# A change to a kernel

A Trainium2 kernel in Tile. Each change is traced through the code before it is run; then its result is given, and at the end why.

## The inputs

From the reference program:

~~~python
D_MODEL = 1024
BATCH = 1
SEQ = 256
DEPTH = 1
SSD_EXPAND = 2
D_INNER = SSD_EXPAND * D_MODEL
SSD_HEAD_DIM = 64
SSD_HEADS = D_INNER // SSD_HEAD_DIM
SSD_GROUPS = 4
SSD_HEADS_PER_GROUP = SSD_HEADS // SSD_GROUPS
SSD_STATE = 128
SSD_CONV = 4
SSD_CHUNK = 128
SSD_CONV_DIM = D_INNER + 2 * SSD_GROUPS * SSD_STATE
MLA_HEADS = 16
MLA_Q_LORA = 256
MLA_KV_LORA = 128
MLA_NOPE = 64
MLA_ROPE = 32
MLA_QK_DIM = MLA_NOPE + MLA_ROPE
MLA_V_DIM = 64
MLA_WIDTH = MLA_HEADS * MLA_V_DIM
ROPE_THETA = 10000.0
ATTN_Q_BLOCK = 128
D_FF = 2816
FFN_CONV = 3
NORM_EPS = 1e-6
OFF_Z = D_INNER
OFF_XBC = OFF_Z + SSD_CONV_DIM
OFF_DT = OFF_XBC + SSD_HEADS
OFF_QA = OFF_DT + MLA_Q_LORA
OFF_KVA = OFF_QA + MLA_KV_LORA
OFF_KR = OFF_KVA + MLA_ROPE
IN_COLS = OFF_KR + 2 * D_MODEL
HEAD_DIM = 64
NEG = -1e30
NSA_HEADS = 12
NSA_KV_GROUPS = 3
NSA_HPG = NSA_HEADS // NSA_KV_GROUPS
CMP_BLOCK = 32
CMP_STRIDE = 16
CMP_HIDDEN = 256
SLC_BLOCK = 64
SLC_TOPK = 16
WIN_SIZE = 512
SLC_Q_BLOCK = 64
def setup_inputs(seed=0):
    out = dict(first_inputs(seed))
    for name, value in second_inputs(seed + 1).items():
        if name != "x":
            out[name + "_2"] = value
    return out
def setup_inputs(seed=0):
    import zlib
    import numpy as np
    out = dict(_drawn_inputs(seed))
    spreads = {}
    factors = {'norm_mix_g': 2.873,
     'conv_ssd_b': 3.523,
     'ssd_norm_g': 4.988,
     'q_a_norm_g': 8.0,
     'kv_a_norm_g': 8.0,
     'q_norm_g': 8.0,
     'k_norm_g': 8.0,
     'gate_b': 8.0,
     'norm_ffn_g': 3.823,
     'conv_ffn_b': 3.987,
     'norm1_g_2': 8.0,
     'q_norm_a_2': 8.0,
     'k_norm_cmp_2': 33.671,
     'k_norm_slc_2': 8.0,
     'k_norm_win_2': 8.0,
     'cmp_k_pos_2': 7.266,
     'q_norm_b_2': 8.0,
     'k_norm_b_2': 8.0,
     'norm2_g_2': 11.682,
     'd_skip': 3.253,
     'cmp_v_pos_2': 8.0}
    for name, (base, spread) in spreads.items():
        noise = np.random.default_rng([zlib.crc32(name.encode()), seed]).standard_normal(out[name].shape)
        drawn = base * np.exp(spread * noise) if base else spread * noise
        out[name] = __import__('jax').numpy.asarray(drawn.astype(out[name].dtype))
    for name, factor in factors.items():
        out[name] = (out[name] * factor).astype(out[name].dtype)
    return out
~~~

## The kernel

This version passes the check below. Parts that the changes do not touch are left out, as marked.

~~~python
import heapq
import math
from contextlib import contextmanager
import concourse.bass as bass
import concourse.tile as tile
from concourse import bacc
from concourse import mybir
F32 = mybir.dt.float32
F32R = mybir.dt.float32r
BF = mybir.dt.bfloat16
I32 = mybir.dt.int32
AF = mybir.ActivationFunctionType
OP = mybir.AluOpType
AX = mybir.AxisListType
P = 128
T = 256
NTT = 2
D = 1024
EPS = 1e-6
NEG = -1e30
D_FF = 2816
NFF = D_FF // P
C_GELU = math.sqrt(2.0 / math.pi)
O_Z, O_XBC, O_A, O_GT = 0, 2048, 5120, 5568
Q2, KC2, KS2, KW2, QB2, KB2, VB2, GA2, GB2 = 0, 768, 1152, 1536, 1956, 2724, 3492, 4260, 5284
NARENA = 53
WRAW = 3
WHL = 5
WRANK = -1000
WOFF = -2000
PASSES = 3
def _np():
    import numpy as np
    return np
def _blk(w, kts, cols):
    np = _np()
    return np.concatenate([w[k * P:(k + 1) * P, c0:c0 + n] for k in kts for c0, n in cols], axis=1)
def _tiles(w, ms, kts, c0=0):
    np = _np()
    return np.concatenate([w[k * P:(k + 1) * P, c0 + m * P:c0 + (m + 1) * P] for m in ms for k in kts], axis=1)
XBC_PAIRS = []
# ... lines 42 to 46 left out
def _weights():
    out = []
    def add(key, width, src, fn):
        out.append((key, width, src, fn))
# ... lines 51 to 58 left out
    for g in range(4):
        for i in range(3 * g, 3 * g + 3):
            add(("xbc", i), 2048, "w_in", lambda w, pr=XBC_PAIRS[i]: _tiles(w, pr, range(8), O_XBC))
        for i in range(2):
            add(("z", g, i), 2048, "w_in", lambda w, g=g, i=i: _blk(w, range(4 * i, 4 * i + 4), [(O_Z + 512 * g, 512)]))
# ... lines 64 to 74 left out
    for n in range(2):
        for i in range(6):
            ks = range(4 * i, min(4 * i + 4, NFF))
            add(("dn", n, i), 512 * len(ks), "w_down", lambda w, n=n, ks=ks: _blk(w, ks, [(512 * n, 512)]))
    for nm, c0, n in A2_CHUNKS:
        for i in range(2):
# ... lines 81 to 99 left out
def _woff():
    off, o = {}, 0
    for key, width, _, _ in _weights():
        off[key] = (o, width)
        o += P * width
    return off, o
def _cut(key, w):
    return 768 if key[0] == "mla" else w // 2
def _cols(v):
    return v.reshape(-1, P).T
def _rows(v):
    np = _np()
    return np.broadcast_to(v.reshape(1, -1), (P, v.size))
def _rope_tab(pos, dim):
    np = _np()
    half = dim // 2
    inv = (np.float32(1.0) / (np.float32(10000.0) ** (np.arange(0, dim, 2, dtype=np.float32) / np.float32(dim)))).astype(np.float32)
    ang = np.asarray(pos, np.float32)[:, None] * inv[None, :]
    c, s = np.cos(ang).astype(np.float32), np.sin(ang).astype(np.float32)
    return np.concatenate([c, c], 1), np.concatenate([s, s], 1)
def _tok(a):
    return a.reshape(NTT, P, -1).transpose(1, 0, 2).reshape(P, -1)
def _consts():
    np = _np()
    c = []
    def add(key, width, fn):
        c.append((key, width, fn))
    def vec(key, src, n):
        add(key, n, lambda i, src=src: _cols(i[src][0]))
    def row(key, src, n):
        add(key, n, lambda i, src=src: _rows(i[src][0]))
# ... lines 131 to 145 left out
    p = np.arange(P)
    add("tri", P, lambda i: (p[:, None] <= p[None, :]).astype(np.float32))
    causal = np.where(p[:, None] >= p[None, :], 0.0, NEG).astype(np.float32)
    add("mcaus", P, lambda i: causal)
    add("mseg", P, lambda i: np.ascontiguousarray(causal.T))
    vec("conv_b", "conv_ssd_b", 24)
    for j in range(4):
# ... lines 153 to 168 left out
    ce, se = _rope_tab(np.tile(np.concatenate([cend, cend]), 4), 64)
# ... lines 170 to 180 left out
        q = np.arange(qt * P, qt * P + P)[:, None]
        k = np.arange((qt + 1) * P)[None, :]
        m = [np.where((q >= k) & ((q - k) % d == 0) & (q - k <= w), 0.0, NEG).astype(np.float32) for w, d in dil]
        add(("mdil", qt), 3 * P * (qt + 1), lambda i, m=m: np.concatenate(m, 1))
    return c
C_EARLY = "ident"
def _coff():
    off, o, early = {}, 0, None
    for key, width, _ in _consts():
        off[key] = (o, width)
        o += width
        if key == C_EARLY:
            early = o
    return off, o, early
@contextmanager
def _pools(tc):
    with tc.tile_pool(name="consts", bufs=1) as c, tc.tile_pool(name="wts", bufs=1) as w, \
            tc.tile_pool(name="arena", bufs=1) as a, tc.tile_pool(name="small", bufs=1) as s, \
            tc.tile_pool(name="psum", bufs=1, space=bass.MemoryType.PSUM) as p:
        yield dict(consts=c, wts=w, arena=a, small=s, psum=p)
class _Noted(Exception):
    pass
def _net(tc, x_in, wts, cst, out, dbg=None):
    plan = _Plan()
    nd = bacc.Bacc("TRN2", target_bir_lowering=False, num_devices=1)
    aps = [x_in, wts, cst, out] + list((dbg or {}).values())
    dry = [nd.dram_tensor(a.name, a.shape, F32, kind="ExternalInput" if i < 3 else "ExternalOutput").ap() for i, a in enumerate(aps)]
    try:
        with tile.TileContext(nd) as td, _pools(td) as plan.pools:
            _body(plan, *dry[:4], dict(zip(dbg or {}, dry[4:])))
            raise _Noted
    except _Noted:
        pass
    plan.make()
    nc = tc.nc
    with _pools(tc) as pools, tc.manual_schedule():
        plan.replay(dict(V=nc.vector, A=nc.scalar, PE=nc.tensor, S=nc.sync), pools,
                    {d.tensor.name: a for d, a in zip(dry, aps)})
def _body(plan, x_in, wts, cst, out, dbg):
    woff, _ = _woff()
    coff, ncst, nearly = _coff()
    V, A, PE = _Eng(plan, "V"), _Eng(plan, "A"), _Eng(plan, "PE")
    DQ = _Eng(plan, "D", "S")
    def show(name, ap):
        if name in dbg:
            DQ.dma_start(dbg[name], ap)
    def a2(name, dtype=F32):
        return plan.tile("arena", [P, 512], dtype, name, "a", NARENA)
    def small(name, n, dtype=F32):
        return plan.tile("small", [P, n], dtype, name, "s%d" % (32 if n <= 32 else 64), 40 if n <= 32 else 8)
    def ps_acc(name):
        return plan.tile("psum", [P, 512], F32, name, "acc", 3)
    def ps_s(name):
        t = plan.tile("psum", [P, 512], F32, name, "g", 5)
        plan.whole.add(t.tensor.name)
        return t
    def ps_tr(name):
        return plan.tile("psum", [P, 512], F32, name, "g", 5)
    def ps_o(name):
        return plan.tile("psum", [P, 512], F32, name, "g", 5)
    def rank(name, c=0):
        a, b = RANK[name]
        plan.rank = a + b * c
    def need(key):
        o, w = woff[key]
        src = wts[o:o + P * w].rearrange("(p n) -> p n", p=P)
        cut = _cut(key, w)
        parts = []
        plan.block = key
        for a, b in ((0, cut), (cut, w)):
            raw = plan.tile("wts", [P, 1024], F32, "wraw", "wraw", WRAW)
            DQ.dma_start(raw[:, :b - a], src[:, a:b])
            hi = plan.tile("wts", [P, 1024], F32R, "whi", "whi", WHL)
            lo = plan.tile("wts", [P, 1024], F32R, "wlo", "wlo", WHL)
            A.activation(hi[:, :b - a], raw[:, :b - a], AF.Copy)
            V.tensor_tensor(lo[:, :b - a], raw[:, :b - a], hi[:, :b - a], op=OP.subtract)
            parts.append((a, hi, lo))
        plan.block = None
        return parts
    def wsl(w, o, n):
        a, hi, lo = w[1] if o >= w[1][0] else w[0]
        return hi[:, o - a:o - a + n], lo[:, o - a:o - a + n]
    xt = plan.tile("consts", [P, NTT, D], F32, "xres")
    plan.rank = WRANK - 1
    for tt in range(NTT):
        DQ.dma_start(xt[:, tt, :], x_in[tt * P:(tt + 1) * P, :])
    nkeep = coff[("mdil", 0)][0]
    call = plan.tile("consts", [P, nkeep], F32, "call")
    DQ.dma_start(call[:, :nearly], cst[:, :nearly])
    plan.rank = 0
    DQ.dma_start(call[:, nearly:], cst[:, nearly:nkeep])
    def C(key):
        o, n = coff[key]
        return call[:, o:o + n]
    ident = C("ident")
    identb = plan.tile("consts", [P, P], BF, "identb")
    V.tensor_copy(identb, ident)
    identr = plan.tile("consts", [P, 32], F32R, "identr")
    V.tensor_copy(identr, ident[:, :32])
    mcaus = plan.tile("consts", [P, 2, P], BF, "mcaus")
    V.tensor_copy(mcaus, C("mcaus")[:, None, :].to_broadcast([P, 2, P]))
    mseg = plan.tile("consts", [P, 2, P], BF, "mseg")
    V.tensor_copy(mseg, C("mseg")[:, None, :].to_broadcast([P, 2, P]))
    ones = plan.tile("consts", [P, P], F32, "ones")
    V.memset(ones, 1.0)
    def rsqrt_(m, n, p=P):
        ti = small("nti", n, I32)
        y = small("ny", n)
        t = small("nt", n)
        V.tensor_scalar(ti[:p], m[:p].bitcast(I32), 1, None, op0=OP.logical_shift_right)
        V.tensor_scalar(y[:p].bitcast(I32), ti[:p], -1.0, 1597463007.0, op0=OP.mult, op1=OP.add)
        for _ in range(3):
            V.tensor_tensor(t[:p], y[:p], y[:p], op=OP.mult)
            V.scalar_tensor_tensor(t[:p], t[:p], -0.5, m[:p], op0=OP.mult, op1=OP.mult)
            V.scalar_tensor_tensor(y[:p], t[:p], 1.5, y[:p], op0=OP.add, op1=OP.mult)
        return y
    def meps(ss, n, scale, p=P):
        m = small("nm", n)
        V.tensor_scalar(m[:p], ss, scale, EPS, op0=OP.mult, op1=OP.add)
        return m
    def copy(out_, in_, scale=None):
        plan.copy(out_, in_, scale)
    def split(dst, ps, scale=None):
        hi, lo = dst
        if scale is None:
            A.activation(hi, ps, AF.Copy)
            V.tensor_tensor(lo, ps, hi, op=OP.subtract)
        else:
            A.activation(hi, ps, AF.Identity, scale=scale)
            V.scalar_tensor_tensor(lo, ps, scale, hi, op0=OP.mult, op1=OP.subtract)
    def hl(name, n, tag="a"):
        out_ = []
        for i in range(n):
            h = a2(name + "h", F32R)
            l = a2(name + "l", F32R)
            out_.append((h.rearrange("p (a b) -> p a b", a=2), l.rearrange("p (a b) -> p a b", a=2)))
        return out_
    def norm_T(x, gain, name):
        plan.rank, back = WRANK - 1, plan.rank
        xn = []
        for tt in range(NTT):
# ... lines 322 to 332 left out
        for i in range(4):
# ... lines 334 to 338 left out
            for j in range(2):
                k = 2 * i + j
                split((res[i][0][:, j], res[i][1][:, j]), ps[:, j], gain[:, k:k + 1])
        plan.rank = back
        return res
    def mmA(ps, act, tt, k0, nk, w, n, woffs, start, stop):
        for k in range(nk):
            hi, lo = act[(k0 + k) // 2]
            s = slice(tt * P, (tt + 1) * P)
            xh, xl = hi[:, (k0 + k) % 2, s], lo[:, (k0 + k) % 2, s]
            wh, wl = wsl(w, woffs(k), n)
            PE.matmul(ps, xh, wh, start=start and k == 0, stop=False)
            PE.matmul(ps, xh, wl, start=False, stop=False)
            PE.matmul(ps, xl, wh, start=False, stop=stop and k == nk - 1)
    def mmB(ps, act, w, nk, woffs, k0=0):
        for k in range(nk):
            hi, lo = act[(k0 + k) // 2]
            xh, xl = hi[:, (k0 + k) % 2], lo[:, (k0 + k) % 2]
            wh, wl = wsl(w, woffs(k), P)
            PE.matmul(ps, wh, xh, start=k == 0, stop=False)
            PE.matmul(ps, wh, xl, start=False, stop=False)
            PE.matmul(ps, wl, xh, start=False, stop=k == nk - 1)
    def chunkA(keys, act, n, kper):
        ps = [ps_acc("pa") for _ in range(NTT)]
        nb = len(keys)
        for b, key in enumerate(keys):
            w = need(key)
            nk = woff[key][1] // n
            for tt in range(NTT):
                mmA(ps[tt][:, :n], act, tt, b * kper, nk, w, n, lambda k: k * n, b == 0, b == nb - 1)
        return ps
    def pairB(key, act, nk=8):
        ps = ps_acc("pb").rearrange("p (a b) -> p a b", a=2)
        w = need(key)
        for m in range(2):
            mmB(ps[:, m], act, w, nk, lambda k: (m * nk + k) * P)
        return ps
    def bc(ap, shape):
        return ap.to_broadcast(list(shape))
    x1 = block1(locals())
    if x1 is not None:
        block2(locals(), x1)
ENGS = ("PE", "A", "V", "D")
LAT = {(a, b): v for a, r in (("PE", (0.0, 197.0, 196.0, 900.0)), ("A", (225.0, 143.0, 142.0, 150.0)),
                              ("V", (210.0, 165.0, 127.0, 150.0)), ("D", (250.0, 210.0, 210.0, 0.0))) for b, v in zip(ENGS, r)}
WTAGS = ("wraw", "whi", "wlo")
class _Plan:
    def __init__(self):
        self.ops, self.hist, self.slot, self.bufs = [], {}, {}, {}
        self.rank, self.block, self.base = 0, None, None
        self.whole, self.made, self.calls, self.pools = set(), {}, [], None
    def tile(self, pool, shape, dtype, name, tag=None, bufs=None):
        kw = dict(name=name) if tag is None else dict(name=name, tag=tag, bufs=bufs)
        t = self.pools[pool].tile(shape, dtype, **kw)
        self.made[t.tensor.name] = (pool, shape, dtype, kw)
        if tag is not None:
            self.slot[t.tensor.name] = tag
            self.bufs[tag] = bufs
        return t
    def copy(self, out, in_, scale):
        if scale is None:
            two = [("A", "activation", (out, in_, AF.Copy), {}), ("V", "tensor_copy", (out, in_), {})]
        else:
            two = [("A", "activation", (out, in_, AF.Identity), dict(scale=scale)),
                   ("V", "tensor_scalar", (out, in_, scale, None), dict(op0=OP.mult))]
        self.calls.append(two)
        self.note(*two[0], other=two[1])
    @staticmethod
    def _box(ap):
        (ps, pn), free = ap.ap[0], ap.ap[1:]
        p0, f0 = divmod(ap.offset, ps) if ps else (0, ap.offset)
        return p0, p0 + pn, f0, f0 + 1 + sum(abs(s) * (n - 1) for s, n in free)
    @staticmethod
    def _cost(eng, op, outs, ins):
        n = max(a.free_size() for a in outs[:1] + ins)
        ptr = sum(1 for a in ins if a.free_size() == 1) if n > 1 else 0
        psum = any(a.space == bass.MemoryType.PSUM for a in ins)
        if eng == "D":
            return max(150.0, 1.422 * n)
        if eng == "PE":
            n = outs[0].free_size()
            if op == "transpose":
                return max(n / 1.2, 107.0) + 2.5
            return (2 * max(n / 1.2, 107.0) if ins[0].dtype == F32 else max(n / 2.4, 107.0)) + 2.5
        if eng == "A":
            return 0.833 * n + (51.0 if psum else 93.0) + 93.0 * (ptr + len(outs) - 1)
        fast = op in ("tensor_scalar", "tensor_copy", "memset") and not psum
        return (0.52 if fast else 1.042) * n + 68.0 + 61.0 * ptr
    def note(self, eng, op, args, kw, other=None):
        aps = [a for a in list(args) + list(kw.values()) if hasattr(a, "tensor")]
        outs = [args[0]]
        if kw.get("accum_out") is not None:
            outs.append(kw["accum_out"])
        ins = [a for a in aps if all(a is not o for o in outs)]
        i = len(self.ops)
        deps, tiles = set(), {}
        acc = [(a, False) for a in ins if a.tensor.name in self.hist or a.tensor.name in self.slot] + [(a, True) for a in outs]
        for a, wr in acc:
            t = a.tensor.name
            bank = a.space == bass.MemoryType.PSUM
            tiles[t] = tiles.get(t, False) or wr
            b = self._box(a)
            for j, bj, wj in self.hist.get(t, ()):
                if j != i and (wr or wj):
                    whole = bank and (self.ops[j][0] != eng or wr and wj)
                    if whole or (b[0] < bj[1] and bj[0] < b[1] and b[2] < bj[3] and bj[2] < b[3]):
                        deps.add(j)
        for a, wr in acc:
            t, b = a.tensor.name, self._box(a)
            h = self.hist.setdefault(t, [])
            if wr:
                h[:] = [e for e in h if not (e[0] in deps and e[2] and b[0] <= e[1][0] and e[1][1] <= b[1] and b[2] <= e[1][2] and e[1][3] <= b[3])]
            h.append((i, b, wr))
        if not deps and self.base is not None and self.block is None:
            deps.add(self.base)
        who = {eng: self._cost(eng, op, outs, ins)}
        if other is not None:
            who[other[0]] = self._cost(other[0], other[1], outs, ins)
        self.ops.append((eng, who, self.rank, deps, list(tiles), self.block))
    def replay(self, engines, pools, drams):
        real = dict(drams)
        def swap(a):
            if not hasattr(a, "tensor"):
                return a
            t = a.tensor.name
            if t not in real:
                pool, shape, dtype, kw = self.made[t]
                real[t] = pools[pool].tile(shape, dtype, **kw)
            r = bass.AP(tensor=real[t].tensor, offset=a.offset, ap=a.ap)
            return r if r.dtype == a.dtype else r.bitcast(a.dtype)
        for i in sorted(range(len(self.ops)), key=lambda i: self.at[i]):
            eng, op, args, kw = self.calls[i][0 if self.on[i] == self.ops[i][0] else 1]
            getattr(engines[eng], op)(*[swap(a) for a in args], **{k: swap(a) for k, a in kw.items()})
    def make(self):
        ops = self.ops
        n = len(ops)
        succ = [[] for _ in range(n)]
        for i, op in enumerate(ops):
# ... lines 477 to 484 left out
        for i, op in enumerate(ops):
            for t in op[4]:
                if t in self.whole and t not in shut:
                    if op[0] == "PE":
                        lead.setdefault(t, []).append(i)
                    else:
                        shut.add(t)
        for t, g in lead.items():
            ext = {j for i in g for j in ops[i][3]} - set(g)
            outer[t] = len(ext)
            for j in ext:
                opens.setdefault(j, []).append(t)
# ... lines 497 to 499 left out
        for _ in range(PASSES):
            first = {}
            for i, op in enumerate(ops):
                if op[5] is None:
                    for j in op[3]:
                        if ops[j][5] is not None:
                            first[ops[j][5]] = min(first.get(ops[j][5], 1e12), start[i])
            seq = {k: r for r, k in enumerate(sorted(first, key=lambda k: first[k]))}
            total, start, on = self._run(graph, seq)
            if best is None or total < best[0]:
                best = (total, start, on)
        self.total, self.start, self.on = best
# ... lines 512 to 514 left out
    def _run(self, graph, seq):
        ops, slot = self.ops, self.slot
        n = len(ops)
        succ, uses, outer, opens = graph[0], dict(graph[1]), dict(graph[2]), graph[3]
        free_w = seq is None
        if free_w:
            prio = [(op[2], i) for i, op in enumerate(ops)]
        else:
            cons = {}
            for op in ops:
                if op[5] is None:
                    for j in op[3]:
                        k = ops[j][5]
                        if k is not None:
                            cons[k] = min(cons.get(k, 1e9), op[2])
            prio = [(op[2], i) if op[5] is None else (max(WRANK, cons[op[5]] + WOFF) + 0.001 * seq[op[5]], i) for i, op in enumerate(ops)]
        left = [len(op[3]) for op in ops]
        est = [0.0] * n
        avail = dict(self.bufs)
        held = set()
        ready = {e: [] for e in ENGS}
# ... lines 536 to 538 left out
        start, on = [None] * n, [None] * n
        events = [(0.0, 0, i) for i in range(n) if not left[i]]
        done = 0
        while done < n:
            if not events:
                raise RuntimeError("no instruction can go on: %s" % [k for k, v in avail.items() if v == 0])
            now = events[0][0]
            while events and events[0][0] <= now:
# ... lines 547 to 550 left out
                elif kind == 2:
                    for t in opens.get(i, ()):
                        outer[t] -= 1
                        if not outer[t]:
                            for e, pr in parked.pop(t, ()):
                                heapq.heappush(ready[e], pr)
                    for t in ops[i][4]:
                        if t in uses:
                            uses[t] -= 1
                            if not uses[t] and t in held:
                                held.discard(t)
                                k = slot[t]
                                avail[k] += 1
                                for e, pr in parked.pop(k, ()):
                                    heapq.heappush(ready[e], pr)
            for e in ENGS:
                if clock[e] > now:
# ... lines 568 to 570 left out
                while q:
                    pr = heapq.heappop(q)
                    j = pr[1]
                    if start[j] is not None:
                        continue
                    new = [] if free_w and ops[j][5] is not None else [
                        t for t in ops[j][4] if t in slot and t not in held and not (free_w and slot[t] in WTAGS)]
                    stop = None
                    for t in new:
                        if outer.get(t):
                            stop = t
                    if stop is None and new:
                        for k in {slot[t] for t in new}:
                            if avail[k] < sum(slot[t] == k for t in new):
                                stop = k
                    if stop is None:
                        i = j
                        break
                    parked.setdefault(stop, []).append((e, pr))
                if i is None:
                    continue
                for t in new:
# ... lines 593 to 595 left out
                done += 1
                if free_w and ops[i][5] is not None:
                    end = fin = now
                elif e == "D":
# ... lines 600 to 608 left out
                for j in succ[i]:
                    t = fin + (min(LAT[e, x] for x in ops[j][1]) if end > now else 0.0)
                    if t > est[j]:
                        est[j] = t
                    left[j] -= 1
                    if not left[j]:
                        heapq.heappush(events, (est[j], 0, j))
        return max(clock.values()), start, on
class _Eng:
    def __init__(self, plan, eng, queue=None):
        self._p, self._k, self._q = plan, eng, queue or eng
    def __getattr__(self, op):
        def call(*args, **kw):
            self._p.calls.append([(self._q, op, args, kw)])
            self._p.note(self._k, op, args, kw)
        return call
class _NS:
    def __init__(self, d):
        self.__dict__.update(d)
def _rope(V, dst, src, tc_, ts_, H, half, ta, tb):
    p = src.shape[0]
    dd = 2 * half
    V.tensor_tensor(ta, src, tc_[:, None, :].to_broadcast([p, H, dd]), op=OP.mult)
    V.tensor_tensor(tb, src, ts_[:, None, :].to_broadcast([p, H, dd]), op=OP.mult)
    V.tensor_tensor(dst[:, :, :half], ta[:, :, :half], tb[:, :, half:], op=OP.subtract)
    V.tensor_tensor(dst[:, :, half:], ta[:, :, half:], tb[:, :, :half], op=OP.add)
RANK = {"mla": (1, 1.0), "ssd": (1.5, 1.0), "proj": (1.6, 1.0), "sp": (3.5, 1.0), "mp": (10, 0), "gate": (20, 0),
        "mix": (30, 0), "in2": (40, 0), "cmp": (41, 0), "nsa": (42, 1.0), "in3": (50, 0), "dil": (52, 0),
        "gate2": (60, 0), "mix2": (70, 0), "ffn2": (80, 0)}
def block1(env):
    S = _NS(env)
    V, A, PE, C, a2, small = S.V, S.A, S.PE, S.C, S.a2, S.small
    ps_s, ps_tr, ps_o, show = S.ps_s, S.ps_tr, S.ps_o, S.show
    xt, ident, identb = S.xt, S.ident, S.identb
    cb = S.plan.tile("consts", [P, 16], F32, "gateb2")
    gs2 = S.plan.tile("consts", [P, 16], F32, "gssd2")
    hb = S.plan.tile("consts", [P, 32], F32, "dskip2")
    na = S.plan.tile("consts", [P, 32], F32, "negA")
    tq = [S.plan.tile("consts", [P, NTT, 32], F32, "ropet%d" % i) for i in range(4)]
    def early():
        for j, nm in enumerate(("q", "k")):
            for i, tb in enumerate(("cos32", "sin32")):
                V.tensor_tensor(tq[2 * j + i], C(tb).rearrange("p (t d) -> p t d", t=NTT),
                                C("gr96" + nm)[:, None, 64:].to_broadcast([P, NTT, 32]), op=OP.mult)
    def early2():
        V.tensor_scalar(cb, C("gate_b"), 0.5, None, op0=OP.mult)
        V.tensor_scalar(gs2, C("g_ssd"), 0.5, None, op0=OP.mult)
        V.tensor_scalar(hb, C("d_skip"), 0.5, None, op0=OP.mult)
        A.activation(na, C("a_log"), AF.Exp)
        V.tensor_scalar(na, na, -1.0, None, op0=OP.mult)
    hT = S.norm_T(xt, C("g_mix"), "hT")
    early()
    early2()
    dth = S.plan.tile("consts", [P, 64], F32, "dth")
    dthv = dth.rearrange("p (t h) -> p t h", t=NTT)
    acum = S.plan.tile("consts", [P, 64], F32, "acum")
    nacum = S.plan.tile("consts", [P, 64], F32, "nacum")
    dte = S.plan.tile("consts", [P, 32], F32, "dte")
    ea = S.plan.tile("consts", [P, 32], F32, "ea")
    aTh = S.plan.tile("consts", [32, 256], F32R, "aTh")
    aTl = S.plan.tile("consts", [32, 256], F32R, "aTl")
    qkv, lat, krvs, quarters, used = [], [], [], [], []
    ymT = []
    proj, done, tg, mixA, yacc, ysT = {}, [], {}, [], [], []
    def mla_in():
        qkv.extend(a2("qkv") for _ in range(NTT))
        ps = S.chunkA([("a0", 0), ("a0", 1)], hT, 448, 4)
        for tt in range(NTT):
            S.copy(qkv[tt][:, :448], ps[tt][:, :448])
        m4 = small("m4", 4)
        krss = small("krss", 2)
        junk = a2("junk")
        for tt in range(NTT):
            for j, (c0, n) in enumerate(((32, 256), (288, 128))):
                ss = small("ss1", 1)
                A.activation(junk[:, :n], qkv[tt][:, c0:c0 + n], AF.Square, accum_out=ss)
                V.tensor_scalar(m4[:, 2 * tt + j:2 * tt + j + 1], ss, 1.0 / n, EPS, op0=OP.mult, op1=OP.add)
            A.activation(junk[:, :32], qkv[tt][:, 416:448], AF.Square, accum_out=krss[:, tt:tt + 1])
        r4 = S.rsqrt_(m4, 4)
# ... lines 688 to 709 left out
    def mla_quarter(c):
# ... lines 711 to 717 left out
        for tt in range(NTT):
            psq = S.ps_acc("pq")
            S.mmA(psq[:, :384], lat, tt, 0, 2, wq, 384, lambda kk: kk * 384, True, True)
            jk = a2("jk")
            S.copy(q[tt][:, :384], psq[:, :384])
            A.activation(jk[:, :384], psq[:, :384], AF.Square)
            V.tensor_reduce(stv[:, tt, 0], jk[:, :384].rearrange("p (h d) -> p h d", h=4), AX.X, OP.add)
        for tt in range(NTT):
            psk = S.ps_acc("pk")
            S.mmA(psk, lat, tt, 2, 1, wq, 512, lambda kk: 768, True, True)
            jk = a2("jk")
            A.activation(jk[:, :256], psk[:, :256], AF.Square)
# ... lines 730 to 747 left out
    def mla_attn(c):
# ... lines 749 to 751 left out
        for hp in range(2):
# ... lines 753 to 765 left out
            for i in range(2):
                h = 2 * hp + i
                s = ps_s("psS")
                PE.matmul(s[:, 0:128], qT[:96, i, 0:128], kT[:96, i, 0:128], start=True, stop=False)
                PE.matmul(s[:, 0:128], identb, S.mcaus[:, 0], start=False, stop=True)
                PE.matmul(s[:, 128:384], qT[:96, i, 128:256], kT[:96, i, :], start=True, stop=False)
                PE.matmul(s[:, 256:384], identb, S.mcaus[:, 0], start=False, stop=True)
                mx = small("mx", 2)
                V.tensor_reduce(mx[:, 0:1], s[:, 0:128], AX.X, OP.max)
                V.tensor_reduce(mx[:, 1:2], s[:, 128:384], AX.X, OP.max)
                nb = small("nb", 2)
                V.scalar_tensor_tensor(nb, mx, -1.0, sclq[:, h], op0=OP.mult, op1=OP.mult)
                pr = a2("prob")
                A.activation(pr[:, 0:128], s[:, 0:128], AF.Exp, bias=nb[:, 0:1], scale=sclq[:, h, 0:1],
                             accum_out=den[:, 0, i:i + 1])
                A.activation(pr[:, 128:384], s[:, 128:384], AF.Exp, bias=nb[:, 1:2], scale=sclq[:, h, 1:2],
                             accum_out=den[:, 1, i:i + 1])
                pt = ps_tr("trp")
                for j in range(3):
                    PE.transpose(pt[:, j * P:(j + 1) * P], pr[:, j * P:(j + 1) * P], ident)
                pT = a2("probT")
                S.copy(pT[:, :384], pt[:, :384])
                vs = slice(h * 64, h * 64 + 64)
                PE.matmul(po[:, 0, i], pT[:, 0:128], v[:, 0, vs], start=True, stop=True)
                PE.matmul(po[:, 1, i], pT[:, 128:256], v[:, 0, vs], start=True, stop=False)
                PE.matmul(po[:, 1, i], pT[:, 256:384], v[:, 1, vs], start=False, stop=True)
            rd = small("rd", 4)
            V.reciprocal(rd, den.rearrange("p t h -> p (t h)"))
# ... lines 794 to 805 left out
    def mla_out():
        for i in range(4):
            ps = S.pairB(("mp", i), ymT)
            t = a2("mixA").rearrange("p (a b) -> p a b", a=2)
            S.copy(t, ps)
            mixA.append(t)
    def decays():
# ... lines 813 to 819 left out
        A.activation(e, xx, AF.Abs)
        A.activation(e, e, AF.Exp, scale=-1.0)
        u = small("spu", 64)
        V.tensor_scalar(u, e, 2.0, None, op0=OP.add)
        V.reciprocal(u, u)
        V.tensor_tensor(e, e, u, op=OP.mult)
        V.tensor_tensor(u, e, e, op=OP.mult)
        acc = small("spa", 64)
        V.tensor_scalar(acc, u, 2.0 / 17, 2.0 / 15, op0=OP.mult, op1=OP.add)
        for n in (13, 11, 9, 7, 5, 3, 1):
            V.tensor_tensor(acc, acc, u, op=OP.mult)
            V.tensor_scalar(acc, acc, 2.0 / n, None, op0=OP.add)
        V.tensor_tensor(acc, acc, e, op=OP.mult)
        V.scalar_tensor_tensor(dt, xx, 0.0, acc, op0=OP.max, op1=OP.add)
        show("dt", dt)
        V.tensor_scalar(dth, dt, 0.5, None, op0=OP.mult)
        dA = small("dA", 64)
        V.tensor_tensor(dA.rearrange("p (t h) -> p t h", t=NTT), dtv, na[:, None, :].to_broadcast([P, NTT, 32]), op=OP.mult)
        pc = ps_s("pcum")
        PE.matmul(pc[:, 0:64], C("tri"), dA, start=True, stop=True)
        PE.matmul(pc[:, 64:128], S.ones, dA, start=True, stop=True)
        S.copy(acum, pc[:, 0:64])
        V.tensor_scalar(nacum, pc[:, 0:64], -1.0, None, op0=OP.mult)
        V.tensor_tensor(dte, pc[:, 64:96], acum[:, 0:32], op=OP.subtract)
        A.activation(dte, dte, AF.Exp)
        V.tensor_scalar(dte, dte, 0.5, None, op0=OP.mult)
        A.activation(ea, acum[:, 32:64], AF.Exp)
        V.tensor_scalar(ea, ea, 0.5, None, op0=OP.mult)
        pa = ps_tr("tra")
        for ck in range(2):
            PE.transpose(pa[:32, ck * P:(ck + 1) * P], acum[:, ck * 32:(ck + 1) * 32], ident)
        S.copy(aTh, pa[:32, :256])
        V.tensor_tensor(aTl, pa[:32, :256], aTh, op=OP.subtract)
    def gate(i):
        ps = S.pairB(("gt", i), hT)
        t = a2("tg").rearrange("p (a b) -> p a b", a=2)
        for m in range(2):
            A.activation(t[:, m], ps[:, m], AF.Tanh, scale=0.5, bias=cb[:, 2 * i + m:2 * i + m + 1])
        tg[i] = t
    def ssd_in(g):
        cv = {}
        for i in range(3 * g, 3 * g + 3):
            ps = S.pairB(("xbc", i), hT)
            tp = a2("cv").rearrange("p (a b) -> p a b", a=2)
            for m in range(2):
                ch = XBC_PAIRS[i][m]
                t = tp[:, m]
                A.activation(t, ps[:, m], AF.Identity, scale=C(("conv_w", 3))[:, ch:ch + 1], bias=C("conv_b")[:, ch:ch + 1])
                for j in range(3):
                    d = 3 - j
                    V.scalar_tensor_tensor(t[:, d:], ps[:, m, :T - d], C(("conv_w", j))[:, ch:ch + 1], t[:, d:],
                                           op0=OP.mult, op1=OP.add)
                cv[ch] = t
            th = a2("cvt").rearrange("p (a b) -> p a b", a=2)
            A.activation(th, tp, AF.Tanh, scale=0.5)
            V.scalar_tensor_tensor(tp, th, 1.0, tp, op0=OP.add, op1=OP.mult)
        if g == 0:
            show("B0", cv[16])
        zz = [a2("zz") for _ in range(NTT)]
        psz = S.chunkA([("z", g, 0), ("z", g, 1)], hT, 512, 4)
        for tt in range(NTT):
            th = a2("zt")
            A.activation(th, psz[tt], AF.Tanh, scale=0.5)
            V.scalar_tensor_tensor(zz[tt], th, 1.0, psz[tt], op0=OP.add, op1=OP.mult)
        proj[g] = (cv, zz)
    def ssd(g):
        cv, zz = proj.pop(g)
        Bt, Ct = cv[16 + g], cv[20 + g]
        pb = ps_s("psc")
        for ck in range(2):
            PE.matmul(pb[:, ck * P:(ck + 1) * P], Bt[:, ck * P:(ck + 1) * P], Ct[:, ck * P:(ck + 1) * P], start=True, stop=True)
        PE.transpose(pb[:, 256:384], Bt[:, 0:128], ident)
        sc = a2("sc")
        A.activation(sc[:, :256], pb[:, :256], AF.Copy, scale=0.25)
        S.copy(sc[:, 256:384], pb[:, 256:384])
        xd = []
        xD = []
        for tt in range(NTT):
            px = ps_tr("trx")
            for j in range(4):
                PE.transpose(px[:, j * P:(j + 1) * P], cv[4 * g + j][:, tt * P:(tt + 1) * P], ident)
            pxv = px.rearrange("p (h d) -> p h d", h=8)
            xd_ = a2("xdt")
            V.tensor_tensor(xd_.rearrange("p (h d) -> p h d", h=8), pxv,
                            dthv[:, tt, 8 * g:8 * g + 8][:, :, None].to_broadcast([P, 8, 64]), op=OP.mult)
            xD_ = a2("xsD")
            V.tensor_tensor(xD_.rearrange("p (h d) -> p h d", h=8), pxv,
                            hb[:, 8 * g:8 * g + 8][:, :, None].to_broadcast([P, 8, 64]), op=OP.mult)
            xd.append(xd_)
            xD.append(xD_)
        xe = a2("xdte")
        V.tensor_tensor(xe.rearrange("p (h d) -> p h d", h=8), xd[0].rearrange("p (h d) -> p h d", h=8),
                        dte[:, 8 * g:8 * g + 8][:, :, None].to_broadcast([P, 8, 64]), op=OP.mult)
        pst = ps_s("pst")
        PE.matmul(pst, sc[:, 256:384], xe, start=True, stop=True)
        stt_ = a2("state")
        S.copy(stt_, pst)
        MT = []
        for hh in range(4):
            dec = a2("dec").rearrange("p (i a b) -> p i a b", i=2, a=2)
            for i in range(2):
                h = 8 * g + 2 * hh + i
                pr = ps_s("prow")
                oh = S.identr[:32, h:h + 1].to_broadcast([32, P])
                PE.matmul(pr[:, :256], oh, aTh, start=True, stop=False)
                PE.matmul(pr[:, :256], oh, aTl, start=False, stop=False)
                PE.matmul(pr[:, :256], identb, S.mseg.rearrange("p a b -> p (a b)"), start=False, stop=True)
                for ck in range(2):
                    A.activation(dec[:, i, ck, :], pr[:, ck * P:(ck + 1) * P], AF.Exp,
                                 bias=nacum[:, ck * 32 + h:ck * 32 + h + 1])
            dv = dec.rearrange("p i a b -> p i (a b)")
            V.tensor_tensor(dv, dv, sc[:, None, :256].to_broadcast([P, 2, 256]), op=OP.mult)
            MT.append(dec)
        yg = []
        for ck in range(2):
            py = ps_o("py")
            for i in range(8):
                PE.matmul(py[:, i * 64:(i + 1) * 64], MT[i // 2][:, i % 2, ck, :], xd[ck][:, i * 64:(i + 1) * 64],
                          start=True, stop=True)
            y = a2("y")
            V.tensor_tensor(y, py, xD[ck], op=OP.add)
            if ck == 1:
                pf = ps_s("pyoff")
                PE.matmul(pf, Ct[:, 128:256], stt_, start=True, stop=True)
                tf = a2("yoff")
                V.tensor_tensor(tf.rearrange("p (h d) -> p h d", h=8), pf.rearrange("p (h d) -> p h d", h=8),
                                ea[:, 8 * g:8 * g + 8][:, :, None].to_broadcast([P, 8, 64]), op=OP.mult)
                V.tensor_tensor(y, y, tf, op=OP.add)
            if g == 0:
                show("yssd%d" % ck, y)
            V.tensor_tensor(y, y, zz[ck], op=OP.mult)
            jk = a2("jy")
            ss = small("ssy", 1)
# ... lines 953 to 967 left out
    def ssd_out(g):
        for i in range(2):
            w = S.need(("sp", g, i))
            for j in range(2):
# ... lines 972 to 979 left out
                else:
                    V.tensor_tensor(yacc[p_], ps, yacc[p_], op=OP.add)
    rk = S.rank
    rk("mla")
    mla_in()
# ... lines 985 to 1006 left out
        V.scalar_tensor_tensor(yacc[i], tg[i], 1.0, yacc[i], op0=OP.add, op1=OP.mult)
        V.tensor_tensor(yacc[i], yacc[i], mixA[i], op=OP.add)
# ... lines 1009 to 1020 left out
    for i in range(NFF):
        ps = S.pairB(("up", i), hT)
        ts = []
        for m in range(2):
            ch = i + m * NFF
            t = a2("fcv")[:, :T]
            A.activation(t, ps[:, m], AF.Identity, scale=C(("fconv_w", 2))[:, ch:ch + 1], bias=C("fconv_b")[:, ch:ch + 1])
            for j in range(2):
                d = 2 - j
# ... lines 1030 to 1034 left out
        V.tensor_tensor(sg, sg, ts[1], op=OP.mult)
# ... lines 1036 to 1038 left out
    x2 = xt
    S.plan.base = len(S.plan.ops) - 1
    for n in range(2):
        ps = S.chunkA([("dn", n, i) for i in range(6)], uT, 512, 4)
# ... lines 1043 to 1047 left out
def block2(env, x2):
    S = _NS(env)
    V, A, PE, C, a2, small = S.V, S.A, S.PE, S.C, S.a2, S.small
    ps_s, ps_tr, ps_o, show = S.ps_s, S.ps_tr, S.ps_o, S.show
    ident, identb = S.ident, S.identb
    def rtab(nm, cos, sin, nt):
        res = []
        for i, t in enumerate((cos, sin)):
            r = S.plan.tile("consts", [P, nt, 64], F32, "rt%s%d" % (nm, i))
            V.tensor_tensor(r, C(t).rearrange("p (t d) -> p t d", t=nt), C("gr_" + nm)[:, None, :].to_broadcast([P, nt, 64]),
                            op=OP.mult)
            res.append(r)
        return res
# ... lines 1061 to 1063 left out
    for qt in range(2):
        m = S.plan.tile("consts", [P, 3, P * (qt + 1)], BF, "mdil%d" % qt)
        o, n = S.coff[("mdil", qt)]
        for c in range(qt + 1):
            st = a2("mstage")
            S.DQ.dma_start(st[:, :384], S.cst[:, o + 384 * c:o + 384 * c + 384])
            S.copy(m.rearrange("p a b -> p (a b)")[:, 384 * c:384 * c + 384], st[:, :384])
        mdil.append(m)
    S.rank("in2")
    hT = S.norm_T(x2, C("g_n1"), "hT")
    def chunk(nm, n):
        return S.chunkA([(nm, 0), (nm, 1)], hT, n, 4)
    def sumsq(src, dst, nh):
        jk = a2("jk")
        A.activation(jk[:, :nh * 64], src, AF.Square)
        V.tensor_reduce(dst, jk[:, :nh * 64].rearrange("p (h d) -> p h d", h=nh), AX.X, OP.add)
    def rope_ps(dst, src, tab, tt, nh):
        ra = a2("ra")[:, :nh * 64].rearrange("p (h d) -> p h d", h=nh)
        rb = a2("rb")[:, :nh * 64].rearrange("p (h d) -> p h d", h=nh)
        _rope(V, dst, src, tab[0][:, tt], tab[1][:, tt], nh, 32, ra, rb)
    def h64(ap):
        return ap.rearrange("p (h d) -> p h d", d=64)
    ps = chunk("kc", 384)
# ... lines 1087 to 1105 left out
    gv = S.plan.tile("arena", [P, NTT, 12, 3], F32, "gv")
# ... lines 1107 to 1148 left out
    def transposed(rot):
        res = []
        for j0 in (0, 2):
            nj = min(2, 3 - j0)
            pt = ps_tr("trq2").rearrange("p (a b) -> p a b", a=2)
            for j in range(nj):
                for tt in range(NTT):
                    PE.transpose(pt[:, j, tt * P:(tt + 1) * P], rot[tt][:, (j0 + j) * P:(j0 + j + 1) * P], ident)
            t = a2("qT2").rearrange("p (a b) -> p a b", a=2)
            S.copy(t[:, :nj], pt[:, :nj])
            res += [t[:, j] for j in range(nj)]
        return res
    sclA = S.plan.tile("arena", [P, 12, NTT], F32, "sclA")
# ... lines 1162 to 1189 left out
    V.tensor_scalar(hs, hs, 0.044715, 1.0, op0=OP.mult, op1=OP.add)
    V.tensor_tensor(hs, hs, hx, op=OP.mult)
    A.activation(hs, hs, AF.Tanh, scale=2.0 * C_GELU)
    V.scalar_tensor_tensor(hx, hs, 1.0, hx, op0=OP.add, op1=OP.mult)
# ... lines 1194 to 1197 left out
    hk = S.plan.tile("arena", [P, 2, 3, 32], F32, "hk")
# ... lines 1199 to 1229 left out
    kbd = S.plan.tile("arena", [P, 3, 2, 16], F32, "kbd")
# ... lines 1231 to 1240 left out
    sc = a2("scmp")[:, :384]
# ... lines 1242 to 1325 left out
    sclB = S.plan.tile("arena", [P, 12, NTT], F32, "sclB")
    qbT, kbT, vb = [], [], [[None, None], [None, None]]
    sclK = S.plan.tile("arena", [P, 12, NTT], F32, "sclK")
# ... lines 1329 to 1412 left out
        A.activation(t, ps, AF.Tanh, scale=0.5)
# ... lines 1414 to 1419 left out
        V.scalar_tensor_tensor(t, tg[i], 1.0, ps, op0=OP.add, op1=OP.mult)
# ... lines 1421 to 1429 left out
        V.tensor_tensor(t, t, mixA[i], op=OP.add)
# ... lines 1431 to 1446 left out
        V.tensor_tensor(t, r, r, op=OP.mult)
# ... lines 1448 to 1459 left out
    wts = np.empty(total, np.float32)
# ... lines 1461 to 1468 left out
def kernel(**inputs):
# ... lines 1470 to 1475 left out
    args = [nc.dram_tensor(n, a.shape, _mybir.dt.from_np(a.dtype), kind="ExternalInput").ap() for n, a in arrays.items()]
    args.append(nc.dram_tensor("out_0_dram", (1, T, D), _mybir.dt.float32, kind="ExternalOutput").ap())
# ... lines 1478 to 1482 left out
~~~

## The check

Each version is built for the chip and then run in the instruction-level simulator with its race detector on. The run must end, and the outputs must be finite and agree with the reference within bounds. A version can fail by a data race, a semaphore race, a deadlock, NaN or inf, wrong values, a read of memory that it has not written, or a refusal by the build. The simulator fills memory that was never written with NaN and refuses most reads of bytes that still belong to an earlier tile. Tile gives a tile its slot at its first write; tiles of one tag take their slots in the order in which the code first writes them, while other ready work may be reordered; a deadlock over slots is found when the kernel is built.

## Change 1, to the kernel above

~~~diff
--- before.py
+++ after.py
@@ -196,8 +196,9 @@
 def _pools(tc):
     with tc.tile_pool(name="consts", bufs=1) as c, tc.tile_pool(name="wts", bufs=1) as w, \
             tc.tile_pool(name="arena", bufs=1) as a, tc.tile_pool(name="small", bufs=1) as s, \
-            tc.tile_pool(name="psum", bufs=1, space=bass.MemoryType.PSUM) as p:
-        yield dict(consts=c, wts=w, arena=a, small=s, psum=p)
+            tc.tile_pool(name="psum", bufs=1, space=bass.MemoryType.PSUM) as p, \
+            tc.tile_pool(name="dram", bufs=1, space=bass.MemoryType.DRAM) as d:
+        yield dict(consts=c, wts=w, arena=a, small=s, psum=p, dram=d)
 class _Noted(Exception):
     pass
 def _net(tc, x_in, wts, cst, out, dbg=None):
@@ -385,7 +386,7 @@
 class _Plan:
     def __init__(self):
         self.ops, self.hist, self.slot, self.bufs = [], {}, {}, {}
-        self.rank, self.block, self.base = 0, None, None
+        self.rank, self.block, self.base, self.hold = 0, None, None, None
         self.whole, self.made, self.calls, self.pools = set(), {}, [], None
     def tile(self, pool, shape, dtype, name, tag=None, bufs=None):
         kw = dict(name=name) if tag is None else dict(name=name, tag=tag, bufs=bufs)
@@ -405,6 +406,8 @@
         self.note(*two[0], other=two[1])
     @staticmethod
     def _box(ap):
+        if ap.space == bass.MemoryType.DRAM:
+            return 0, 1, 0, 1
         (ps, pn), free = ap.ap[0], ap.ap[1:]
         p0, f0 = divmod(ap.offset, ps) if ps else (0, ap.offset)
         return p0, p0 + pn, f0, f0 + 1 + sum(abs(s) * (n - 1) for s, n in free)
@@ -449,6 +452,8 @@
             if wr:
                 h[:] = [e for e in h if not (e[0] in deps and e[2] and b[0] <= e[1][0] and e[1][1] <= b[1] and b[2] <= e[1][2] and e[1][3] <= b[3])]
             h.append((i, b, wr))
+        if self.hold is not None:
+            deps.add(self.hold)
         if not deps and self.base is not None and self.block is None:
             deps.add(self.base)
         who = {eng: self._cost(eng, op, outs, ins)}
@@ -665,8 +670,8 @@
     nacum = S.plan.tile("consts", [P, 64], F32, "nacum")
     dte = S.plan.tile("consts", [P, 32], F32, "dte")
     ea = S.plan.tile("consts", [P, 32], F32, "ea")
-    aTh = S.plan.tile("consts", [32, 256], F32R, "aTh")
-    aTl = S.plan.tile("consts", [32, 256], F32R, "aTl")
+    aT = S.plan.tile("consts", [32, 256], F32, "aT")
+    aD = S.plan.tile("dram", [32, 256], F32, "aD")
     qkv, lat, krvs, quarters, used = [], [], [], [], []
     ymT = []
     proj, done, tg, mixA, yacc, ysT = {}, [], {}, [], [], []
@@ -848,8 +853,8 @@
         pa = ps_tr("tra")
         for ck in range(2):
             PE.transpose(pa[:32, ck * P:(ck + 1) * P], acum[:, ck * 32:(ck + 1) * 32], ident)
-        S.copy(aTh, pa[:32, :256])
-        V.tensor_tensor(aTl, pa[:32, :256], aTh, op=OP.subtract)
+        S.copy(aT, pa[:32, :256])
+        S.DQ.dma_start(aD, aT)
     def gate(i):
         ps = S.pairB(("gt", i), hT)
         t = a2("tg").rearrange("p (a b) -> p a b", a=2)
@@ -890,7 +895,9 @@
             PE.matmul(pb[:, ck * P:(ck + 1) * P], Bt[:, ck * P:(ck + 1) * P], Ct[:, ck * P:(ck + 1) * P], start=True, stop=True)
         PE.transpose(pb[:, 256:384], Bt[:, 0:128], ident)
         sc = a2("sc")
-        A.activation(sc[:, :256], pb[:, :256], AF.Copy, scale=0.25)
+        first = len(S.plan.ops)
+        V.scalar_tensor_tensor(sc[:, :256].rearrange("p (a b) -> p a b", a=2), pb[:, :256].rearrange("p (a b) -> p a b", a=2), 0.25,
+                               C("tri")[:, None, :].to_broadcast([P, 2, P]), op0=OP.mult, op1=OP.mult)
         S.copy(sc[:, 256:384], pb[:, 256:384])
         xd = []
         xD = []
@@ -917,18 +924,15 @@
         MT = []
         for hh in range(4):
             dec = a2("dec").rearrange("p (i a b) -> p i a b", i=2, a=2)
+            dv = dec.rearrange("p i a b -> p i (a b)")
+            h = 8 * g + 2 * hh
+            S.plan.hold = first
+            S.DQ.dma_start(dv.rearrange("p i n -> p (i n)"), bass.AP(tensor=aD.tensor, offset=h * 256, ap=[[0, P], [1, 512]]))
+            S.plan.hold = None
             for i in range(2):
-                h = 8 * g + 2 * hh + i
-                pr = ps_s("prow")
-                oh = S.identr[:32, h:h + 1].to_broadcast([32, P])
-                PE.matmul(pr[:, :256], oh, aTh, start=True, stop=False)
-                PE.matmul(pr[:, :256], oh, aTl, start=False, stop=False)
-                PE.matmul(pr[:, :256], identb, S.mseg.rearrange("p a b -> p (a b)"), start=False, stop=True)
                 for ck in range(2):
-                    A.activation(dec[:, i, ck, :], pr[:, ck * P:(ck + 1) * P], AF.Exp,
-                                 bias=nacum[:, ck * 32 + h:ck * 32 + h + 1])
-            dv = dec.rearrange("p i a b -> p i (a b)")
-            V.tensor_tensor(dv, dv, sc[:, None, :256].to_broadcast([P, 2, 256]), op=OP.mult)
+                    A.activation(dec[:, i, ck, :], dec[:, i, ck, :], AF.Exp, bias=nacum[:, ck * 32 + h + i:ck * 32 + h + i + 1])
+            V.scalar_tensor_tensor(dv, dv, 1.0, sc[:, None, :256].to_broadcast([P, 2, 256]), op0=OP.min, op1=OP.mult)
             MT.append(dec)
         yg = []
         for ck in range(2):
~~~

### Trace

1. The diff, hunk by hunk.
- `_pools`: adds a pool `dram` in DRAM, `bufs=1`.
- `_Plan.__init__`: adds `self.hold`.
- `_box`: every DRAM access gets the box `(0, 1, 0, 1)`.
- `note`: adds `self.hold` to `deps`.
- `block1`: `aTh`, `aTl` (F32R, [32, 256]) become `aT` (SBUF, F32) and `aD` (DRAM, F32, [32, 256]).
- `decays`: `pa` is copied to `aT`; an SP DMA writes `aD`.
- `ssd`, scores: `sc[:, :256]` is now written by VectorE as `0.25 * pb * tri`, reading PSUM tag `g`; `first` is that op's index.
- `ssd`, loop `hh`: the `prow` tiles (tag `g`) and their matmuls go. A broadcast DMA from `aD` fills `dec` (tag `a`), Exp runs in place, then `min(dv, 1.0) * sc`.

2. Is the DRAM round trip ordered? `S.DQ.dma_start(aD, aT)` writes; the load reads `bass.AP(tensor=aD.tensor, ...)`. The Trainium skill, "DMA: Bandwidth & Descriptors", states that two DMAs on one queue are not ordered, so a semaphore wait is needed. In the plan, the store enters `self.hist` under the name of `aD`, the load finds `a.tensor.name in self.hist`, and the two equal boxes overlap, so the load is replayed after the store. In `swap`, both become `bass.AP(tensor=real[t].tensor, ...)` of one pool tile, and Tile derives the read-after-write semaphore from that tile's access history. The order of `decays()` and `ssd(g)` is in lines 985 to 1006, left out; `ssd` reads `nacum`, `dte` and `ea`, which only `decays` writes, so `decays` comes first.

3. Are the load's indices in bounds? `h = 8 * g + 2 * hh`, `offset = h * 256`, 512 elements.
- g=0, hh=0: elements 0..511, heads 0 and 1.
- g=1, hh=2: h=12, elements 3072..3583, heads 12 and 13.
- g=3, hh=3: h=30, elements 7680..8191; `aD` holds 32 × 256 = 8192.

All 8192 elements come from `S.copy(aT, pa[:32, :256])`, whose two transposes fill columns 0..127 and 128..255. Row h, column `ck*128 + n`, is `acum[n, ck*32 + h]`, which lands at `dec[:, i, ck, n]`. The source step 0 is a broadcast; the same DMA page allows a repeated source, and both sides are F32, so SP needs no cast. The outer dimension is 128 on both sides. The destination names each of its 512 columns once.

4. Bias index: `ck * 32 + h + i` equals the old `ck * 32 + (8g + 2hh + i)`; the largest is 32 + 30 + 1 = 63, inside `nacum` [P, 64].

5. Is the mask kept? Old: `mseg = causal.T` is 0 where n ≥ p and NEG elsewhere, added before Exp. New: `tri[p, n] = (p <= n)` multiplies `sc`. Same triangle, per chunk through `to_broadcast([P, 2, P])`. The factor 0.25 stays. `sc[:, 256:384]` is still copied unmasked for `pst`. The new op has one PSUM tensor input (`pb`) and one SBUF input, an immediate scalar, all from partition 0: legal on VectorE.

6. What does Exp see without the mask? The argument is `acum[n] - acum[p]` for head h. `dA = dt * na` with `na = -exp(a_log)` and `dt` a softplus, so `acum` falls along the chunk. For n ≥ p the argument is ≤ 0, as before. For n < p it is now positive, the sum of `dt * exp(a_log)` over p − n tokens, up to 127 of them. fp32 Exp overflows above about 88.7. With p=127, n=0 this needs a mean `dt * A` of 88.7 / 127 ≈ 0.70.

The draw of `a_log` and the dt bias is in `first_inputs`, not printed. Printed is `norm_mix_g` scaled by 2.873, which widens the dt projection. As an estimate: if the projection has unit spread before scaling, it has about 2.9 after, and even with a bias near −4 the mean softplus is about 0.15 (2.9 × E[(Z − 1.4)+] ≈ 0.11 plus the smooth part). Any of the 32 heads with A above about 5 then overflows. The kernel's own `OP.min` with 1.0 has its main use in exactly this case. So `A.activation(dec[:, i, ck, :], dec[:, i, ck, :], AF.Exp, ...)` very probably writes +inf, or a saturated value, into the lower triangle of `dec`.

7. Does the next line absorb it? `V.scalar_tensor_tensor(dv, dv, 1.0, sc..., op0=OP.min, op1=OP.mult)` gives min(inf, 1.0) = 1.0, then 1.0 × 0 = 0, as `sc` is 0 there. No inf × 0 arises, since `min` comes before `mult`. On the diagonal the argument is exactly 0, because the DMA path carries the same fp32 value that `nacum` negates (`acum` and `nacum` both come from `pc[:, 0:64]`). `MT` is finite and matches the old values. The inf therefore lives in SBUF between one ScalarE write and one VectorE read. The check asks for finite outputs but also lists NaN or inf as a failure; whether the simulator stops on an inf written to an intermediate tile, the Trainium skill does not say. The same holds for the passing code only in the other direction: there Exp of −1e30 gives 0 and no inf is ever stored.

8. Removed waits and neighbours. Gone are the waits of `prow` matmuls on `aTh`/`aTl` and of Exp on `prow`. Exp now waits on the load into `dec` (Tile, read-after-write). The four Exps write disjoint 128-column parts of `dec`; the VectorE op reads all four and `sc[:, :256]`. PSUM `pb` is now read by VectorE at columns 0..255 and by `S.copy` (ScalarE or VectorE) at 256..383 in one bank. `note` adds no edge for two reads, but Tile serialises any same-bank pair of two engines inside a tensor, which closes the collision.

9. Slots. Each `dec` now takes its `a` slot at the DMA. `hold = first` keeps these loads behind the `sc` write of the same group, so sixteen `dec` tiles are not claimed at the start; at most four per group out of `NARENA = 53`. `first` is a smaller index than each load, and that op does not read `dec`, so no cycle forms. `_run` counts slots and parks ops when `avail[k]` is short. PSUM tag `g` loses eight tiles per group. SBUF shrinks by one [32, 256] tile. In `_cost`, `free_size()` is called on the DRAM pattern, as it already is for the weight loads, whose sources are DRAM slices with a partition-like outer dimension.

10. Weighing. Ordering, bounds, mask and slots close on printed lines. The one new hazard is the unmasked Exp of step 6, which very probably overflows on every schedule. The final output stays finite through `OP.min`, so a pass is quite possible; the fault counted would be an inf on the way, stored in `dec`. A refusal of the step-0 source or a missed DRAM dependency ranks well below. The forecast is a failure by inf in `dec`, at modest confidence, with a pass as the next most likely result.

Verdict before the run: it produces NaN or inf (chance of passing: 42 in 100).

### Result

The version produced NaN or inf.

~~~text
NonfiniteError: dt.float32@dec_781_set:[[512, 128], [1, 128]]_acted has 5391 nonfinite elements, 32.904052734375%
~~~

## Trying a fix

Step 6 found it. The message's [[512, 128], [1, 128]] is one 128 × 128 Exp output in dec; 5391 of 16384 elements are 32.904%, within the strict triangle's 8128. Each argument must be capped at 0 before Exp, because OP.min comes too late.

~~~diff
--- before.py
+++ after.py
@@ -932,5 +932,7 @@
             for i in range(2):
                 for ck in range(2):
-                    A.activation(dec[:, i, ck, :], dec[:, i, ck, :], AF.Exp, bias=nacum[:, ck * 32 + h + i:ck * 32 + h + i + 1])
+                    V.tensor_scalar(dec[:, i, ck, :], dec[:, i, ck, :], nacum[:, ck * 32 + h + i:ck * 32 + h + i + 1], 0.0,
+                                    op0=OP.add, op1=OP.min)
+            A.activation(dv, dv, AF.Exp)
             V.scalar_tensor_tensor(dv, dv, 1.0, sc[:, None, :256].to_broadcast([P, 2, 256]), op0=OP.min, op1=OP.mult)
             MT.append(dec)
~~~

The sum acum[n] - acum[p] is capped at 0 by VectorE, so Exp writes at most about 1 everywhere, and the zeros of sc still mask the triangle. Kept entries change by rounding at most. No tile or slot is added; the four adds, one Exp and the product form one chain through dec. Remaining risks are the pointer and immediate pair in tensor_scalar and a DRAM dependency fault hidden by the first stop. A pass is likely. Chance of passing: 84 in 100.

The patched version passed the check.

The pass confirms that, with each argument capped at 0 before Exp, the build and the simulator accept the version; it was not run on a chip. This cures the overflow at its source and keeps the DRAM round trip and the mask in `sc`. It gives up the bias folded into Exp and the four separate Exps per `dec`, which become one Exp behind four VectorE ops. The old `OP.min` with 1.0 is left with almost nothing to do.

## Why change 1 failed

In the passing kernel `PE.matmul(pr[:, :256], identb, S.mseg...)` added NEG where n < p before Exp, so Exp gave 0 there. The change removed that protection.

The rule comes from the message: a nonfinite activation result stops the run before a later `OP.min` can clamp it.

By the code, min(inf, 1.0) × 0 = 0, so likely only the checker objects. The chip was not run.

The trace in hindsight. Step 6 decided it: the unmasked Exp argument is positive for n < p, and 88.7 / 127 ≈ 0.70 holds.

Step 6 rested on a guessed input spread, since `first_inputs` is not printed; the message confirms the overflow. Step 2 inferred the order of `decays` and `ssd` from the tiles that `ssd` reads, as the lines that call them are left out.

Step 7's open doubt is settled for this case: the simulator stops on an inf that an activation writes to an intermediate tile. The lesser doubts of step 10, the step-0 source and the DRAM dependency, concern lines that the patch leaves as they are, and the patched version passed. That settles them for the build and the simulator only.

To carry over. When a change moves a mask from before an Exp to after it, bound the Exp argument on the formerly masked entries against about 88.7. A clamp placed after Exp comes too late for this check, so where the argument can pass that bound, cap it before Exp. A cap at 0 serves here because the kept arguments are never positive.
